# A change to a kernel

A Trainium2 kernel in Tile. Each change is traced through the code before it is run; then its result is given, and at the end why.

## The inputs

From the reference program:

~~~python
D_MODEL = 1024
BATCH = 1
SEQ = 256
DEPTH = 1
DEC_BATCH = 1
DEC_SEQ = 1024
PAST_LEN = 128
N_GROUPS = 4
D_POOL = D_MODEL
D_CONV = D_MODEL
D_FNET = D_MODEL
G_POOL = D_POOL // N_GROUPS
G_FNET = D_FNET // N_GROUPS
POOL_WINDOWS = (2, 4, 8, 16)
CONV_WIDTH = 31
CONV_PAD = CONV_WIDTH // 2
D_FF = 4 * D_MODEL
D_PLE = 256
N_BRANCH = 3
D_IN = D_POOL + 2 * D_CONV + D_FNET + N_BRANCH * D_MODEL
SPLITS = (D_POOL, D_POOL + 2 * D_CONV, D_POOL + 2 * D_CONV + D_FNET)
EPS = 1e-6
kernel_name = "hybrid_pool_conv_fourier_encoder"
_first_inputs = setup_inputs
_narrow_inputs = setup_inputs
~~~

The reference program's inputs, by name, type and shape:

~~~text
x_prompt: float32 [1, 256, 1024]
x_sample: float32 [1, 1024, 1024]
p_prompt: float32 [1, 1, 256, 256]
p_sample: float32 [1, 1, 1024, 256]
norm_mix_g: float32 [1, 1024]
w_in: float32 [1, 1024, 7168]
b_gate: float32 [1, 3072]
pool_w: float32 [1, 4, 256, 256]
pool_scale: float32 [1, 1024]
conv_w: float32 [1, 31, 1024]
conv_b: float32 [1, 1024]
conv_ln_g: float32 [1, 1024]
conv_ln_b: float32 [1, 1024]
conv_out_w: float32 [1, 1024, 1024]
fnet_w: float32 [1, 4, 256, 256]
w_o: float32 [1, 1024, 1024]
norm_ff_g: float32 [1, 1024]
w_ff1: float32 [1, 1024, 4096]
w_ff2: float32 [1, 4096, 1024]
norm_ple_g: float32 [1, 1024]
w_ple_gate: float32 [1, 1024, 1024]
w_ple_proj: float32 [1, 256, 1024]
final_norm_g: float32 [1024]
~~~

## The kernel

This version passes the check below. Parts that the changes do not touch are left out, as marked.

~~~python
from collections import deque
import numpy as np
import concourse.bass as bass
import concourse.tile as tile
from concourse import mybir
F32 = mybir.dt.float32
F32R = mybir.dt.float32r
AF = mybir.ActivationFunctionType
ALU = mybir.AluOpType
P = 128
KT = 8
S = 1024
R = 256
T = S + R
SLOT = 1288
WIDE = 1328
GAP = 15
TAPS = 31
CW = S + GAP + R
NB = ((0, 512), (512, 512), (1024, 256))
EW, OW = 642, 638
EPS = 1e-6
V_GMIX, V_GFF, V_GPLE, V_GFIN, V_BG, V_PS, V_CB, V_LG, V_LB, V_CWT = 0, 8, 16, 24, 32, 56, 64, 72, 80, 88
NV = V_CWT + KT * TAPS
NEDGE = 4 * 40
NCONST = NV + P + 10 + 1 + 4 + NEDGE
class Weights:
    def __init__(self, nc, pool, units):
        self.nc, self.pool, self.units = nc, pool, units
        self.raw, self.split = {}, {}
        self.loaded = self.prepared = self.at = 0
    def load(self, upto, parts=1):
        todo = []
        while self.loaded < min(upto, len(self.units)):
            i = self.loaded
            if self.units[i][1] is not None:
                self.raw[i] = self.pool.tile([P, 1024], F32, tag="wr", bufs=2, name=f"wr{i}")
# ... lines 38 to 46 left out
    def load_into(self, tiles):
        for t in tiles:
            self.nc.sync.dma_start(out=t[:, :1024], in_=self.units[self.loaded][1])
            self.raw[self.loaded] = t[:, :1024]
            self.loaded += 1
    def prepare_parts(self, parts):
        raw = self.raw.pop(self.prepared)
        hi, lo = self.operands()
        for c in range(0, 1024, 1024 // parts):
            cols = slice(c, c + 1024 // parts)
            self.nc.vector.tensor_copy(out=hi[:, cols], in_=raw[:, cols])
            self.nc.vector.tensor_tensor(out=lo[:, cols], in0=raw[:, cols], in1=hi[:, cols].bitcast(F32),
                                         op=ALU.subtract)
            yield
    def operands(self):
        i = self.prepared
        self.prepared += 1
        self.split[i] = tuple(self.pool.tile([P, 1024], F32R, tag=t, bufs=3, name=f"{t}{i}") for t in ("wh", "wl"))
        return self.split[i]
    def prepare(self, upto):
        nc = self.nc
        while self.prepared < min(upto, len(self.units)):
            i = self.prepared
            self.load(i + 1)
            raw = self.raw.pop(i)
            eng = self.units[i][0]
            hi, lo = self.operands()
            if eng in "dq":
                nc.vector.tensor_copy(out=hi, in_=raw)
            else:
                nc.scalar.activation(out=hi, in_=raw, func=AF.Copy)
            (nc.gpsimd if eng in "pq" else nc.vector).tensor_tensor(
                out=lo, in0=raw, in1=hi[:, :].bitcast(F32), op=ALU.subtract)
    def next(self, ahead=2, loads=3):
        i = self.at
        self.at += 1
        self.prepare(i + 1 + ahead)
        self.load(i + loads + ahead)
        return self.split.pop(i)
def trunk_tile(tc, nc, a):
    from contextlib import ExitStack
    with ExitStack() as ctx:
        _trunk(ctx, tc, nc, a)
def _trunk(ctx, tc, nc, a):
    cp = ctx.enter_context(tc.tile_pool(name="const", bufs=1))
    wp = ctx.enter_context(tc.tile_pool(name="wts", bufs=2))
    bp = ctx.enter_context(tc.tile_pool(name="big", bufs=1))
    dp = ctx.enter_context(tc.tile_pool(name="spill", bufs=1, space=bass.MemoryType.DRAM))
    pm = ctx.enter_context(tc.tile_pool(name="pm", bufs=2, space=bass.MemoryType.PSUM))
    pq = ctx.enter_context(tc.tile_pool(name="pq", bufs=2, space=bass.MemoryType.PSUM))
    ctx.enter_context(tc.manual_schedule(engines={mybir.EngineType.SP}))
    dve, act, pe, pool, sp = nc.vector, nc.scalar, nc.tensor, nc.gpsimd, nc.sync
    BUFS = dict(R=16, F=8, v=2, c=2, q=2, s=3)
    count = [0]
    def slot(tag, dt=F32, name="x"):
        count[0] += 1
        cols = WIDE if tag in "vc" else SLOT
        return bp.tile([P, cols], dt, tag=tag, bufs=BUFS[tag], name=f"{name}{count[0]}")
    def spill(cols, name):
        count[0] += 1
        return dp.tile([P, cols], F32, tag=f"{name}{count[0]}", name=f"d_{name}{count[0]}")
    def mm_psum():
        count[0] += 1
        return pm.tile([P, 1536], F32, tag="mm", name=f"mm{count[0]}")
    def sm_psum():
        count[0] += 1
        return pq.tile([P, 512], F32, tag="sm", name=f"sm{count[0]}")
    def f32(ap):
        return ap.bitcast(F32)
    cst = cp.tile([P, NCONST], F32, name="cst")
# ... lines 117 to 126 left out
    mean_col = cp.tile([P, 1], F32, name="mean_col")
    dve.memset(mean_col, 1.0 / 1024.0)
    def vec(base, i):
        return cst[:, base + i:base + i + 1]
    bg = deque()
    def pump(budget):
        while bg and budget > 0:
            try:
                budget -= next(bg[0])
            except StopIteration:
                bg.popleft()
    def drain():
        pump(1e9)
    def passes(ps, w, x, wc, xo, blocks, first, last, between=None):
        (wh, wl), (xh, xl) = w, x
        for n, (ww, xx) in enumerate(((wh, xh), (wh, xl), (wl, xh))):
            for po, xb, size in blocks:
                ins = pe.matmul(ps[:, po:po + size], ww[:, wc:wc + P], xx[:, xo + xb:xo + xb + size],
                                start=first and n == 0, stop=last and n == 2)
                if between:
                    next(between, None)
        return ins
    TB = tuple((b, b, n) for b, n in NB)
    def mtile(ps, w, xs, wcs, blocks=TB, xo=0, first=True, last=True):
        for j, (x, wc) in enumerate(zip(xs, wcs)):
            passes(ps, w, x, wc, xo, blocks, first and j == 0, last and j == len(xs) - 1)
    def split(src, tag, name, cols=T, lo_tag=None, eng=dve):
        hi = slot(tag, dt=F32R, name=name + "h")
        lo = slot(lo_tag or tag, dt=F32R, name=name + "l")
        act.activation(out=hi[:, :cols], in_=src[:, :cols], func=AF.Copy)
        eng.tensor_tensor(out=lo[:, :cols], in0=src[:, :cols], in1=f32(hi[:, :cols]), op=ALU.subtract)
        return hi, lo
    def token_rsqrt(ss, lo=0, hi=T):
        n = (hi - lo) // P
        pc = sm_psum()
        for _ in token_sums(pc, ss, lo, hi):
            pass
        return rsqrt_of(pc, n)
    def token_sums(pc, ss, lo=0, hi=T):
        for j in range((hi - lo) // P):
            pe.matmul(pc[:, j:j + 1], ss[:, lo + j * P:lo + (j + 1) * P], ones_col, start=True, stop=True)
            yield
    def rsqrt_of(pc, n):
        count[0] += 1
        c = cp.tile([P, 10], F32, tag="cmp", bufs=2, name=f"cmp{count[0]}")
        r = cp.tile([P, 10], F32, tag="cmr", bufs=2, name=f"cmr{count[0]}")
        dve.tensor_scalar(out=c[:, :n], in0=pc[:, :n], scalar1=1.0 / 1024.0, scalar2=EPS,
                          op0=ALU.mult, op1=ALU.add)
        pool.tensor_tensor(out=r[:, :n], in0=c[:, :n], in1=mhalf[:, :n], op=ALU.pow)
        return r
    def token_rows(r, dst, lo=0, hi=T, by_dma=True):
        n = (hi - lo) // P
        if by_dma:
# ... lines 180 to 182 left out
            rt = cp.tile([10, P], F32, tag="cmt", bufs=1, name=f"cmt{count[0]}")
            act.activation(out=rt[:n, :], in_=ps[:n, :P], func=AF.Copy)
            d = dp.tile([1, T], F32, tag=f"rt{count[0]}", name=f"d_rt{count[0]}")
# ... lines 186 to 195 left out
    def token_stat(ss, dst, by_dma=True):
        token_rows(token_rsqrt(ss), dst, by_dma=by_dma)
    def stat_steps(ss, dst, k0, k1):
        r = []
        return {k0: lambda: r.append(token_rsqrt(ss)), k1: lambda: token_rows(r[0], dst)}
# ... lines 201 to 222 left out
    def row_tile(name):
        count[0] += 1
        return cp.tile([P, T], F32, tag="rb", bufs=1, name=f"{name}_{count[0]}")
    W = Weights(nc, wp, units)
    K8 = [k * P for k in range(KT)]
    def pool_raw(b, tag):
        t = slot(tag, name="wpr")
        sp.dma_start(out=t[:, :1024], in_=a["w_pool"][b])
        return t
    PARTS = (slice(0, 512), slice(512, T)), (slice(0, T),)
# ... lines 233 to 243 left out
    F = []
    for k in range(KT):
        t = slot("F", name="xT")
        sp.dma_start(out=t[:, :T], in_=a["xT"][k])
# ... lines 248 to 253 left out
    ph, mw_t, mw_d, X = [], [], [], []
    ss = slot("c", name="ss")
    def square(k):
        if k == 0:
            act.activation(out=ss[:, :T], in_=F[k][:, :T], func=AF.Square)
        else:
            sq = slot("v", name="sq")
            if k == 1:
                pool.tensor_tensor(out=sq[:, :T], in0=F[k][:, :T], in1=F[k][:, :T], op=ALU.mult)
            else:
                act.activation(out=sq[:, :T], in_=F[k][:, :T], func=AF.Square)
            dve.tensor_tensor(out=ss[:, :T], in0=ss[:, :T], in1=sq[:, :T], op=ALU.add)
    def proj(ps, w, i, k, between=None):
        passes(ps, w, ph[k], k * 512 + (i % 4) * P, 0, TB, k == 0, k == 1, between)
    prj = {}
    def proj_out(i, ps):
        st = slot("R" if i < 5 else "s", name="prj")
        act.activation(out=st[:, :T], in_=ps[:, :T], func=AF.Copy)
        prj[i] = st
    def proj_spill(i):
        sp.dma_start(out=proj_d[:, i * T:(i + 1) * T], in_=prj.pop(i)[:, :T])
# ... lines 275 to 287 left out
    def channel_map_out(g, pm_, ps_):
        t = slot("cv"[g % 2], dt=F32R, name="mw")
        for src, h, l, n in ((pm_[:, :512], t[:, :512], t[:, 512:1024], 512),
                             (ps_[:4], mid[0][:4, g * 256:(g + 1) * 256], mid[1][:4, g * 256:(g + 1) * 256], 256)):
            act.activation(out=h, in_=src, func=AF.Copy)
            dve.tensor_tensor(out=l, in0=src, in1=f32(h), op=ALU.subtract)
        mw_t.append(t)
    def xn_scale(k):
        dve.scalar_tensor_tensor(out=F[k][:, :T], in0=F[k][:, :T], scalar=vec(V_GMIX, k), in1=rb,
                                 op0=ALU.mult, op1=ALU.mult)
    def pool_slots():
        return slot("R", dt=F32R, name="wph"), slot("R", dt=F32R, name="wpl")
    def pool_split(raw, hi, lo):
        dve.tensor_copy(out=hi[:, :1024], in_=raw[:, :1024])
        dve.tensor_tensor(out=lo[:, :1024], in0=raw[:, :1024], in1=f32(hi[:, :1024]), op=ALU.subtract)
    first_u = []
    def fold_step(g, h, eng=act):
        w, m = W.next(0, 1), wp[g // 2]
        ps = mm_psum()
        b = (g % 2) * 512
# ... lines 308 to 325 left out
        out = st[:, :1024].rearrange("p (n k j) -> p n k j", n=2, k=4)
        if eng is dve:
            dve.tensor_copy(out=out, in_=src)
        else:
# ... lines 330 to 332 left out
    def map_step(g, w):
        return g, *channel_map(g, w, sm_psum(), sm_psum()[:, :256])
    xnh = []
    def xn_hi(k):
        hi = slot("R", dt=F32R, name="xnh")
        xnh.append(hi)
        return act.activation(out=hi[:, :T], in_=F[k][:, :T], func=AF.Copy)
    def xn_lo(k, eng=dve):
        lo = slot("R", dt=F32R, name="xnl")
        ins = eng.tensor_tensor(out=lo[:, :T], in0=F[k][:, :T], in1=f32(xnh[k][:, :T]), op=ALU.subtract)
        X.append((xnh[k], lo))
        return ins
    E = mybir.EngineType
    with tc.manual_schedule(engines={E.PE, E.DVE, E.Activation, E.Pool}):
        steps = W.prepare_parts(2)
        for k in range(2):
            hi, lo = slot("R", dt=F32R, name="ph"), slot("R", dt=F32R, name="pl")
            next(steps)
            for cols in PARTS[k]:
                act.activation(out=hi[:, cols], in_=pt[k][:, cols], func=AF.Copy)
                dve.tensor_tensor(out=lo[:, cols], in0=pt[k][:, cols], in1=f32(hi[:, cols]), op=ALU.subtract)
            ph.append((hi, lo))
        for _ in steps:
            pass
        ct = slot("R", dt=F32R, name="ct")
        raws = [slot("R", name="wr") for _ in range(2)]
        wp = [pool_slots(), None]
        W.prepare(2)
        w = W.next(0, 1)
        pss = [mm_psum(), mm_psum()]
        for k, blocks, inner in ((0, TB[:1], 1), (0, TB[1:], 1), (1, TB, 0)):
# ... lines 364 to 376 left out
        square(2)
        pool.dma_start(out=ct[:, :1156], in_=a["dft"][4][:, :1156])
        proj_out(1, pss[1])
        square(3)
        W.load_into(raws)
        def proj_tile(i):
            ps = mm_psum()
            proj(ps, w, i, 0)
            proj(ps, w, i, 1)
            return ps
# ... lines 387 to 389 left out
        proj_out(3, proj_tile(3))
        w = W.next(0, 0)
        ps = proj_tile(4)
        square(6)
# ... lines 394 to 420 left out
        mid = [slot("q", dt=F32R, name="mid") for _ in range(2)]
        wf = W.next(0, 1)
        channel_map_out(*map_step(0, wf))
        fold_step(0, 0)
# ... lines 425 to 432 left out
        xn_scale(0)
        wf = W.next(0, 1)
        channel_map_out(*map_step(2, wf))
        xn_hi(0)
# ... lines 437 to 465 left out
        xn_scale(6)
        xn_lo(5, pool)
        xn_hi(6)
        xn_lo(6)
# ... lines 470 to 472 left out
        for t in mw_t:
            mw_d.append(spill(1024, "mw"))
            sp.dma_start(out=mw_d[-1], in_=f32(t[:, :1024]))
        wu = [W.next(0, 3), W.next(0, 3)]
        pss_u = [mm_psum(), mm_psum()]
        for k in range(10):
            for n in range(2):
                j = k - 2 * n
                if 0 <= j < KT:
                    passes(pss_u[n], wu[n], X[j], K8[j], 0, TB, j == 0, j == KT - 1)
    msp_d = dp.tile([16, 1024], F32, tag="msp", name="d_msp")
    for n, t in enumerate((mid[0], mid[1], mid[0], mid[0])):
# ... lines 485 to 509 left out
        bufs = [slot("c", name="w1"), slot("c", name="w2")]
# ... lines 511 to 530 left out
    def pair(xs, blocks=TB, between=()):
        between = dict(between)
        ws = [W.next(), W.next(1)]
        pss = [mm_psum(), mm_psum()]
        for k in range(len(xs) + 2):
# ... lines 536 to 544 left out
    def single():
        w = W.next()
        ps = mm_psum()
        for j in range(KT):
            ins = passes(ps, w, X[j], K8[j], 0, TB, j == 0, j == KT - 1)
            if j in inside:
                with tc.issue_after(ins.ins):
                    inside.pop(j)()
        return ps
    def up_evac(i, ps):
        u = slot("v", name="up")
        for c0, c1 in ((0, 8), (1032, 1040), (1296, 1304)):
            pool.memset(u[:, c0:c1], 0.0)
        act.activation(out=u[:, 8:1032], in_=ps[:, :S], func=AF.Copy)
        act.activation(out=u[:, 1040:1296], in_=ps[:, S:T], func=AF.Copy)
        return u
    gate_d = []
    def gate(i):
        ps = single()
        st = slot("s", name="gt")
        act.activation(out=st[:, :T], in_=ps[:, :T], func=AF.Sigmoid, bias=vec(V_BG, i))
        d = spill(T, "gate")
        act.dma_start(out=d, in_=st[:, :T])
        gate_d.append(d)
    Z = []
    def zsplit(k):
        Z.append(split(F[k], "svcqFFFF"[k], "z", lo_tag="svcqFFFs"[k]))
        yield 1.4
    def fold_weights(g):
        p, m = slot("s", name="wf"), slot("s", name="wf")
        act.dma_start(out=p[:, :1024], in_=w_in[16 + 2 * g])
        act.dma_start(out=m[:, :1024], in_=w_in[17 + 2 * g])
        t = row_tile("wf")
        dve.tensor_tensor(out=t[:, :1024], in0=p[:, :1024], in1=m[:, :1024], op=ALU.add)
        yield 1.14
        dve.tensor_tensor(out=m[:, :1024], in0=p[:, :1024], in1=m[:, :1024], op=ALU.subtract)
        act.dma_start(out=folded[g], in_=t[:, :1024])
        act.dma_start(out=folded[4 + g], in_=m[:, :1024])
        yield 1.14
    fold_q = [fold(k) for k in range(KT)]
    for i, ps in enumerate(pss_u):
        bg.append(pooled(7 - i, up_evac(i, ps)))
# ... lines 587 to 589 left out
    for i in range(2, 8):
# ... lines 591 to 596 left out
        with tc.issue_after(last[0].ins), tc.issue_after(last[1].ins):
            pump(13)
    bg.extend(zsplit(k) for k in range(KT - 1))
    for i in range(2):
        gate(i)
        pump(13)
    bg.append(zsplit(KT - 1))
    drain()
    EB = ((0, 0, 322), (512, 322, 320))
    OB = ((0, 0, 320), (512, 320, 318))
    u_d = {}
    def u_evac(key, ps, blocks, cols):
# ... lines 609 to 613 left out
        if key == ("e", "sp"):
            d = dp.tile([16, EW], F32, tag="usp", name="d_usp")
# ... lines 616 to 621 left out
    for g in range(4):
        w = W.next()
        ps = mm_psum()
        mtile(ps, w, Z, K8, EB)
        u_evac(("e", g), ps, EB, EW)
    wh, wl = W.next()
    dve.tensor_copy(out=wh.rearrange("p (k j) -> p k j", k=KT)[:, :, 4:8],
                    in_=f32(wl.rearrange("p (k j) -> p k j", k=KT)[:, :, 0:4]))
    ps = mm_psum()
    for k in range(KT):
        for n in range(2):
            for po, xb, size in EB:
                pe.matmul(ps[:, po:po + size], wh[:, K8[k]:K8[k] + P], Z[k][n][:, xb:xb + size],
                          start=k == 0 and n == 0, stop=k == KT - 1 and n == 1)
    u_evac(("e", "sp"), ps, EB, EW)
    for g in range(4):
        w = W.next()
        ps = mm_psum()
        mtile(ps, w, Z, K8, OB, xo=EW)
        u_evac(("o", g), ps, OB, OW)
    C = [None] * 8
# ... lines 643 to 649 left out
        dve.tensor_scalar(out=acc[1][:, :CW], in0=v[:, 1:1 + CW], scalar1=wt(1), scalar2=None, op0=ALU.mult)
        yield .9
        for tap in range(2, TAPS):
            d = acc[tap % 2]
            dve.scalar_tensor_tensor(out=d[:, :CW], in0=v[:, tap:tap + CW], scalar=wt(tap), in1=d[:, :CW],
                                     op0=ALU.mult, op1=ALU.add)
            yield 1.48
        c = slot("F", name="vc")
        C[i] = c
        for o0, n, s0 in ((0, S, 0), (S, R, S + GAP)):
            dve.tensor_tensor(out=c[:, o0:o0 + n], in0=acc[0][:, s0:s0 + n], in1=acc[1][:, s0:s0 + n], op=ALU.add)
        yield 1.4
        if i == 0:
            t = slot("q", name="lsum")
            lsum.append(t)
            act.activation(out=t[:, :T], in_=c[:, :T], func=AF.Copy)
        else:
            t = lsum[0]
            dve.tensor_tensor(out=t[:, :T], in0=t[:, :T], in1=c[:, :T], op=ALU.add)
        yield 1.4
    SW, waiting, free = [], deque(), []
    def swish_splits():
        while free and waiting:
            SW.append(split(C[waiting.popleft()], "R", "sw"))
            yield 1.4
    def layernorm():
        t = lsum[0]
        mu = slot("v", name="mu")
        def mean():
            for b, n in NB:
                ps = sm_psum()
                pe.matmul(ps[:, :n], mean_col.to_broadcast([P, P]), t[:, b:b + n], start=True, stop=True)
                act.activation(out=mu[:, b:b + n], in_=ps[:, :n], func=AF.Copy)
        inside[6] = mean
        yield 1e9
        ss = slot("v", name="lss")
        for i in range(8):
            c = C[i]
            dve.tensor_tensor(out=c[:, :T], in0=c[:, :T], in1=mu[:, :T], op=ALU.subtract)
            yield 1.4
            if i == 0:
                act.activation(out=ss[:, :T], in_=c[:, :T], func=AF.Square)
            else:
                sq = slot("c", name="lsq")
                act.activation(out=sq[:, :T], in_=c[:, :T], func=AF.Square)
                dve.tensor_tensor(out=ss[:, :T], in0=ss[:, :T], in1=sq[:, :T], op=ALU.add)
                yield 1.4
        rb = row_tile("rb")
        inside.update(stat_steps(ss, rb, 2, 6))
        yield 1e9
        yield 1e9
        for i in range(8):
            c = C[i]
            dve.tensor_tensor(out=c[:, :T], in0=c[:, :T], in1=rb, op=ALU.mult)
            yield 1.4
            sg = slot("c", name="sw")
            act.activation(out=c[:, :T], in_=c[:, :T], func=AF.Identity, scale=vec(V_LG, i), bias=vec(V_LB, i))
            act.activation(out=sg[:, :T], in_=c[:, :T], func=AF.Sigmoid)
            dve.tensor_tensor(out=c[:, :T], in0=c[:, :T], in1=sg[:, :T], op=ALU.mult)
            yield 1.4
            waiting.append(i)
            yield from swish_splits()
    for i in range(8):
        pg = single()
        sg = slot("s", name="sg")
        act.activation(out=sg[:, :T], in_=pg[:, :T], func=AF.Sigmoid)
        pump(13.5)
        pa = single()
        v = slot("v", name="vp")
        for c0 in (0, GAP + S, GAP + S + GAP + R):
            pool.memset(v[:, c0:c0 + GAP], 0.0)
        dve.tensor_tensor(out=v[:, GAP:GAP + S], in0=pa[:, :S], in1=sg[:, :S], op=ALU.mult)
        dve.tensor_tensor(out=v[:, 2 * GAP + S:2 * GAP + T], in0=pa[:, S:T], in1=sg[:, S:T], op=ALU.mult)
        bg.append(conv(i, v))
        pump(12)
        for n in range(2 if i < 7 else 0):
            gate(2 + 2 * i + n)
            pump(13.5)
    bg.append(layernorm())
    for i in range(16, 24):
        gate(i)
        if i == 23:
            free.append(True)
            bg.appendleft(swish_splits())
        pump(13.5)
    drain()
    def reload(d, tag="s", name="rl", cols=T, dt=F32):
        t = slot(tag, dt=dt, name=name)
        (pool if dt == F32R else sp).dma_start(out=t[:, :cols], in_=d)
        return t
    X = SW
    M = [None] * 8
    D = [None] * 4
    def dft_load(i, tag):
        D[i] = slot(tag, dt=F32R, name="dft")
        pool.dma_start(out=D[i], in_=a["dft"][i])
    def contribute(m, gt, product):
        if M[m] is None:
            M[m] = slot("F", name="m")
            product(M[m])
        else:
            product(gt)
            dve.tensor_tensor(out=M[m][:, :T], in0=M[m][:, :T], in1=gt[:, :T], op=ALU.add)
    def conv_out(m, ps, gt):
        contribute(m, gt, lambda d: dve.tensor_tensor(
            out=d[:, :T], in0=ps[:, :T], in1=gt[:, :T], op=ALU.mult))
    def pool_out(m, r, gt):
        contribute(m, gt, lambda d: dve.scalar_tensor_tensor(
            out=d[:, :T], in0=r[:, :T], scalar=vec(V_PS, m), in1=gt[:, :T], op0=ALU.mult, op1=ALU.mult))
    MW, UP = {}, {}
    def m_load(g):
        t = MW[g] = slot("v", dt=F32R, name="mw")
        pool.dma_start(out=t[:, :1024], in_=mw_d[g])
        pool.dma_start(out=t[:16, 1024:1280], in_=msp_d[:, g * 256:(g + 1) * 256])
    def u_load(par, g):
        UP[(par, g)] = reload(u_d[(par, g)], "c", "u" + par, 2 * (EW if par == "e" else OW), F32R)
    def usp_load():
        nonlocal usp
        usp = slot("R", dt=F32R, name="usp")
        pool.dma_start(out=usp[:16, :EW], in_=u_d[("e", "sp")])
    usp = None
    PAIRS = ((("e", 0), ("e", 128)), (("e", 256), ("e", 384)), (("e", 512), ("o", 0)),
             (("o", 127), ("o", 254)), (("o", 382), ("o", 510)))
    def channel_dft(g, loc):
        ue, uo = UP[("e", g)], UP.pop(("o", g))
        mw = MW[g]
        for j, pair in enumerate(PAIRS):
            ps = sm_psum()
            t = slot("R", dt=F32R, name="pp")
            for q, (par, c0) in enumerate(pair):
                out = ps[:, q * 256:(q + 1) * 256]
                u, width, mo = (ue, EW, 0) if par == "e" else (uo, OW, 256)
                for z, (uu, mm) in enumerate(((0, mo), (0, 512 + mo), (width, mo))):
                    pe.matmul(out, u[:, uu + c0:uu + c0 + P], mw[:, mm:mm + 256],
                              start=z == 0, stop=par == "o" and z == 2)
                if par == "e":
                    pe.matmul(out, usp[:16, c0:c0 + P], mw[:16, 1024:1280], start=False, stop=True)
                loc[(par, c0)] = ((t, q * 256), (t, 512 + q * 256))
            act.activation(out=t[:, :512], in_=ps[:, :512], func=AF.Copy)
            dve.tensor_tensor(out=t[:, 512:1024], in0=ps[:, :512], in1=f32(t[:, :512]), op=ALU.subtract)
            if j == 2 and g == 0:
                last_tokens(g, loc, sm_psum()[:, :4])
            if j == len(PAIRS) - 1 and g < 3:
                u_load("o", g + 1)
            yield
    def last_tokens(g, loc, ps):
        ue, mw = UP.pop(("e", g)), MW.pop(g)
        for ct in range(2):
            out = ps[:, 2 * ct:2 * ct + 2]
            for z, (uu, mm) in enumerate(((0, 0), (0, 512), (EW, 0))):
                pe.matmul(out, mw[:, mm + ct * P:mm + (ct + 1) * P], ue[:, uu + EW - 2:uu + EW],
                          start=z == 0, stop=False)
            pe.matmul(out, mw[:16, 1024 + ct * P:1024 + (ct + 1) * P], usp[:16, EW - 2:EW],
                      start=False, stop=True)
        if g < 3:
            u_load("e", g + 1)
        count[0] += 1
        last = loc["last"] = cp.tile([P, 8], F32, tag="last", bufs=2, name=f"last{count[0]}")
        if g == 0:
            last_evac(last, ps)
    def last_evac(last, ps):
        for ct in range(2):
            dve.tensor_tensor(
                out=last[:, 4 * ct:4 * ct + 4].rearrange("p (i s) -> p i s", i=2),
                in0=ps[:, 2 * ct:2 * ct + 2, None].to_broadcast([P, 2, 2]), in1=last_scale, op=ALU.mult)
    ungated, gated = deque(), deque()
    def gate_mult(eng):
        m, y, gt = ungated.popleft()
        eng.tensor_tensor(out=y[:, :T], in0=y[:, :T], in1=gt[:, :T], op=ALU.mult)
        gated.append((m, y))
    def gate_add():
        m, y = gated.popleft()
        dve.tensor_tensor(out=M[m][:, :T], in0=M[m][:, :T], in1=y[:, :T], op=ALU.add)
    def position_dft(m, loc):
        g, ct = divmod(m, 2)
        gt = reload(gate_d[16 + m])
        ps = mm_psum()
        def tab(i, o0, n):
            return D[i][:, o0:o0 + n], D[i + 1][:, o0:o0 + n]
        def terms(out, *ts):
            for j, (key, (hi, lo)) in enumerate(ts):
                (th, oh), (tl, ol) = loc[g][key]
                for n, (t, off, c) in enumerate(((th, oh, hi), (tl, ol, hi), (th, oh, lo))):
                    pe.matmul(out, t[:, off + ct * P:off + (ct + 1) * P], c,
                              start=j == 0 and n == 0, stop=j == len(ts) - 1 and n == 2)
        terms(ps[:, 0:258], (("e", 0), tab(0, 0, 258)), (("e", 128), tab(0, 258, 258)))
        yield
        terms(ps[:, 1024:1280], (("e", 256), tab(2, 0, 256)), (("e", 384), tab(2, 256, 256)))
        yield
        if ct == 1 and g < 3:
            last_tokens(g + 1, loc[g + 1], ps[:, 260:264])
            yield
        terms(ps[:, 512:768], (("o", 127), tab(0, 516, 256)), (("o", 254), tab(0, 772, 256)))
        yield
        terms(ps[:, 768:1024], (("o", 382), tab(2, 512, 256)), (("o", 510), tab(2, 768, 256)))
        yield
        terms(ps[:, 1280:1536], (("e", 512), tab(2, 1024, 256)), (("o", 0), tab(0, 1028, 256)))
        yield
        be, bo = bs[:, 512 * ct:512 * ct + 256], bs[:, 512 * ct + 256:512 * ct + 512]
        act.activation(out=bs[:, 512 * ct:512 * ct + 512], in_=ps[:, 512:1024], func=AF.Copy)
        y = slot("s" if m == 7 else "q", name="y")
        if ct == 1 and g < 3:
            last_evac(loc[g + 1]["last"], ps[:, 260:264])
        add = [loc[g]["last"][:, 4 * ct + n:4 * ct + n + 1] for n in range(4)]
        for e in range(2):
            dve.scalar_tensor_tensor(out=y[:, 2 * e:512:4], in0=ps[:, e:256:2], scalar=add[e],
                                     in1=be[:, e::2], op0=ALU.add, op1=ALU.subtract)
            dve.scalar_tensor_tensor(out=y[:, 1020 + 2 * e:512:-4], in0=ps[:, 2 - e:256:2], scalar=add[e],
                                     in1=be[:, 2 - e::2], op0=ALU.add, op1=ALU.add)
        dve.tensor_tensor(out=y[:, 1:512:2], in0=ps[:, 1024:1280], in1=bo, op=ALU.subtract)
        dve.tensor_tensor(out=y[:, 1023:512:-2], in0=ps[:, 1024:1280], in1=bo, op=ALU.add)
        yield
        act.activation(out=y[:, 512:513], in_=ps[:, 256:257], func=AF.Identity, bias=add[0])
        for e in range(2):
            act.activation(out=y[:, S + e:T:2], in_=ps[:, 1280 + e:1536:2], func=AF.Identity, bias=add[2 + e])
        ungated.append((m, y, gt))
        yield
    steps = [("conv", 0), ("conv", 1)] + [("pool", 0), ("pool", 1)]
    steps += [s for m in range(2, 5) for s in (("conv", m), ("pool", 2 * m - 2), ("pool", 2 * m - 1))]
    steps += [("conv", m) for m in range(5, 8)]
    def step_load(kind, m):
        if kind == "conv":
            return reload(gate_d[8 + m], "s", "gt")
        return reload(pooled_d[m], "vc"[m % 2], "pl"), reload(gate_d[m], "q", "gt")
    loc = [{} for _ in range(4)]
    ahead = deque(step_load(*s) for s in steps[:2])
    for n, (kind, m) in enumerate(steps):
        if n + 2 < len(steps):
            ahead.append(step_load(*steps[n + 2]))
        now = ahead.popleft()
        if kind == "pool":
            pool_out(m, *now)
            continue
        if m == 5:
            m_load(0)
            m_load(1)
            u_load("e", 0)
            u_load("o", 0)
        if m == 7:
            first = channel_dft(0, loc[0])
            inside.update({0: lambda: (usp_load(), dft_load(0, "R")),
                           1: lambda: dft_load(1, "R"),
                           2: lambda: (dft_load(2, "R"), dft_load(3, "R"))})
            inside.update({k: lambda: next(first) for k in range(4, KT)})
        if m == 0:
            pss = pair(X)
        ps = pss[m] if m < 2 else single()
        if m < 7:
            conv_out(m, ps, now)
    X = []
    bs = row_tile("bs")
    with tc.manual_schedule(engines={E.PE, E.DVE, E.Activation, E.Pool}):
        for _ in first:
            pass
        dve.tensor_tensor(out=now[:, :T], in0=ps[:, :T], in1=now[:, :T], op=ALU.mult)
        gated.append((7, now))
        for g in range(3):
            if g < 2:
                m_load(g + 2)
            pos = [position_dft(2 * g + ct, loc) for ct in range(2)]
            chan = channel_dft(g + 1, loc[g + 1])
            for c in "0000C00C1C011C+1C111":
                if c == "+":
                    gate_mult(pool)
                    gate_add()
                else:
                    next(chan if c == "C" else pos[int(c)])
            for _ in chan:
                pass
            for _ in pos[1]:
                pass
            if g < 2:
                gate_mult(pool)
            gate_add()
        pos = [position_dft(6 + ct, loc) for ct in range(2)]
        X += [split(M[k], "R", "mg", eng=(pool, dve)[k]) for k in range(2)]
        gate_mult(pool)
        for _ in pos[0]:
            pass
        X += [split(M[2], "R", "mg")]
        for _ in pos[1]:
            pass
        gate_mult(dve)
        gate_mult(dve)
        while gated:
            gate_add()
    X += [split(M[k], "R", "mg") for k in range(3, KT)]
    H = [None] * 8
    ss = None
    def square_sum(i, ss, h, lo=0, hi=T, tag="v", sq_tag="q"):
        if ss is None:
            ss = slot(tag, name="hss")
            act.activation(out=ss[:, lo:hi], in_=h[:, lo:hi], func=AF.Square)
        else:
            sq = slot(sq_tag, name="hsq")
            act.activation(out=sq[:, lo:hi], in_=h[:, lo:hi], func=AF.Square)
            dve.tensor_tensor(out=ss[:, lo:hi], in0=ss[:, lo:hi], in1=sq[:, lo:hi], op=ALU.add)
        return ss
    def scaled_split(h, g, name):
        hi = slot("R", dt=F32R, name=name + "h")
        lo = slot("R", dt=F32R, name=name + "l")
        act.activation(out=hi[:, :T], in_=h[:, :T], func=AF.Copy, scale=g)
        dve.scalar_tensor_tensor(out=lo[:, :T], in0=h[:, :T], scalar=g, in1=f32(hi[:, :T]),
                                 op0=ALU.mult, op1=ALU.subtract)
        return hi, lo
    def h_evac(i, ps):
        nonlocal ss
        x = reload(a["xT"][i])
        H[i] = slot("F", name="h")
        dve.tensor_tensor(out=H[i][:, :T], in0=ps[:, :T], in1=x[:, :T], op=ALU.add)
        ss = square_sum(i, ss, H[i])
    for i, ps in enumerate(pair(X)):
        h_evac(i, ps)
    for i in range(2, 8):
        h_evac(i, single())
    X = [scaled_split(H[k], vec(V_GFF, k), "hn") for k in range(KT)]
    rb = row_tile("rb")
    stat = stat_steps(ss, rb, 2, 4)
    ss = None
    XP = []
    for j in range(8):
        hid = []
        pss = pair(X, between=stat) if j == 0 else []
        for i in range(4):
            if j == 0 and i < 2:
                ps = pss[i]
            else:
                ps = single()
            t = slot("s", name="ff")
            dve.scalar_tensor_tensor(out=t[:, :T], in0=ps[:, :T], scalar=0.0, in1=rb, op0=ALU.max, op1=ALU.mult)
            act.activation(out=t[:, :T], in_=t[:, :T], func=AF.Square)
            hi = slot(("v", "v", "c", "c")[i], dt=F32R, name="hh")
            lo = slot(("q", "q", "s", "s")[i], dt=F32R, name="hl")
            act.activation(out=hi[:, :T], in_=t[:, :T], func=AF.Copy)
            dve.tensor_tensor(out=lo[:, :T], in0=t[:, :T], in1=f32(hi[:, :T]), op=ALU.subtract)
            hid.append((hi, lo))
        for q in range(4):
            w = W.next()
            pss2 = [mm_psum(), mm_psum()]
            for ks in ((0, 1), (2, 3)) if q == 0 else ((0, 1, 2, 3),):
                for n in range(2):
                    mtile(pss2[n], w, [hid[k] for k in ks], [k * 256 + n * P for k in ks],
                          first=ks[0] == 0, last=ks[-1] == 3)
            for n in range(2):
                h = H[2 * q + n]
                dve.tensor_tensor(out=h[:, :T], in0=h[:, :T], in1=pss2[n][:, :T], op=ALU.add)
                if j == 7:
                    XP.append(scaled_split(h, vec(V_GPLE, 2 * q + n), "hp"))
                    ss = square_sum(2 * q + n, ss, h, tag="s", sq_tag="R" if q < 3 else "q")
    rb2 = slot("v", name="rb2")
    stat = stat_steps(ss, rb2, 2, 4)
    kept = {}
    fs = None
    def first_gate(i, ps, pj):
        nonlocal fs
        t = slot("s", name="pg")
        for po, xo, m in TB[:2]:
            dve.tensor_tensor(out=t[:, xo:xo + m], in0=ps[:, po:po + m], in1=rb2[:, xo:xo + m], op=ALU.mult)
        act.activation(out=t[:, :S], in_=t[:, :S], func=AF.Sigmoid)
        yield
        dve.tensor_tensor(out=t[:, :S], in0=t[:, :S], in1=pj[:, :S], op=ALU.mult)
        dve.tensor_tensor(out=H[i][:, :S], in0=H[i][:, :S], in1=t[:, :S], op=ALU.add)
        yield
        sq = slot("q", name="hsq")
        act.activation(out=sq[:, :S], in_=H[i][:, :S], func=AF.Square)
        yield
        if fs is None:
            fs = sq
        else:
            dve.tensor_tensor(out=fs[:, :S], in0=fs[:, :S], in1=sq[:, :S], op=ALU.add)
    pss = pair(XP, TB[:2], stat)
    for i in range(8):
        pj = slot("s", name="pj")
        act.dma_start(out=pj[:, :S], in_=proj_d[:, i * T:i * T + S])
        if i < 2:
            ps = pss[i]
        else:
            w = W.next() if i < 7 else W.next(0, 4)
            if i > 4:
                kept[i] = w
            ps = mm_psum()
            mtile(ps, w, XP, K8, TB[:2])
        steps = first_gate(i, ps, pj)
        if i < 7:
            for _ in steps:
                pass
        if i == 3:
            pj2 = [slot("c", name="pj") for _ in range(2)]
            for h in range(2):
                sp.dma_start(out=pj2[h][:, :4 * R].rearrange("p (k t) -> p k t", t=R),
                             in_=proj_d.rearrange("p (k t) -> p k t", t=T)[:, 4 * h:4 * h + 4, S:T])
    with tc.manual_schedule(engines={E.PE, E.DVE, E.Activation, E.Pool}):
        next(steps)
        wk = slot("v", name="wk")
        tk = slot("s", name="tk")
        order = (7, 6, 5, 0, 1, 2, 3, 4)
        fs2 = wk[:, :R]
        pss = {}
        def quarter(t, n):
            return t[:, (n % 4) * R:(n % 4 + 1) * R]
        def gate_a(n):
            t = quarter(tk, n)
            dve.tensor_tensor(out=t, in0=pss[n][:, :R], in1=rb2[:, S:T], op=ALU.mult)
            act.activation(out=t, in_=t, func=AF.Sigmoid)
        def gate_b(n):
            i = order[n]
            t = quarter(tk, n)
            h = H[i][:, S:T]
            dve.tensor_tensor(out=t, in0=t, in1=quarter(pj2[i // 4], i), op=ALU.mult)
            dve.tensor_tensor(out=h, in0=h, in1=t, op=ALU.add)
        def gate_c(n, eng, between=lambda: None):
            i = order[n]
            h = H[i][:, S:T]
            sq = wk[:, (1 + n % 4) * R:(2 + n % 4) * R] if n else fs2
            act.activation(out=sq, in_=h, func=AF.Square)
            between()
            if n:
                eng.tensor_tensor(out=fs2, in0=fs2, in1=sq, op=ALU.add)
            act.activation(out=quarter(hy[i // 4], i), in_=h, func=AF.Copy, scale=vec(V_GFIN, i))
        def out_first(i, eng):
            y = H[i][:, :S]
            if eng is dve:
                dve.scalar_tensor_tensor(out=y, in0=y, scalar=vec(V_GFIN, i), in1=rb[:, :S],
                                         op0=ALU.mult, op1=ALU.mult)
            else:
                eng.tensor_tensor(out=y, in0=y, in1=rb[:, :S], op=ALU.mult)
            sp.dma_start(out=a["yT"][i][:, :S], in_=y)
        by_dve = {4: (0, 1), 5: (2,), 6: (3,)}
        by_pool = {4: (4,), 7: (5,)}
        base = W.at
        for n, i in enumerate(order):
            w = kept[i] if i in kept else W.next(0, 1)
            if n == 3:
                r = token_rsqrt(fs, 0, S)
                W.prepare(base + 3)
            if n == 4:
                hy = [slot("q", name="hy") for _ in range(2)]
                token_rows(r, rb, 0, S, by_dma=False)
            pss[n] = mm_psum()
            mtile(pss[n], w, XP, K8, ((0, S, R),))
            if n > 1:
                gate_b(n - 2)
            for m in {4: (0, 1)}.get(n, (n - 3,) if n > 4 else ()):
                gate_c(m, pool)
            for k in by_dve.get(n, ()):
                out_first(k, dve)
            if n < 2:
                next(steps)
            if n == 7:
                gate_b(6)
                gate_c(5, dve)
                gate_c(6, dve, lambda: gate_a(7))
            else:
                gate_a(n)
            if n == 1:
                next(steps, None)
            if n == 0:
                W.load_into([slot("s", name="wr") for _ in range(2)])
            for k in by_pool.get(n, ()):
                out_first(k, pool)
            if n != 2:
                W.prepare(base + n + 1)
            if 0 < n < 3:
                k = 3 + n
                act.activation(out=H[k][:, :S], in_=H[k][:, :S], func=AF.Copy, scale=vec(V_GFIN, k))
        gate_b(7)
        gate_c(7, dve)
        out_first(6, dve)
        r = token_rsqrt(fs2, 0, R)
        out_first(7, dve)
        token_rows(r, rb, S, T, by_dma=False)
        for q in (2, 3, 0, 1):
            y = hy[q // 2][:, (q % 2) * 2 * R:(q % 2 + 1) * 2 * R].rearrange("p (k t) -> p k t", t=R)
            dve.tensor_tensor(out=y, in0=y, in1=rb[:, None, S:T].to_broadcast([P, 2, R]), op=ALU.mult)
            (sp, act)[q % 2].dma_start(out=a["yT"][2 * q:2 * q + 2, :, S:T].rearrange("k p t -> p k t"), in_=y)
def _round12(x):
    m, e = np.frexp(x.astype(np.float32).astype(np.float64))
    return np.ldexp(np.round(m * 4096.0) / 4096.0, e).astype(np.float32)
def _dft_tables():
    t = np.zeros((5, P, SLOT), np.float64)
    s = np.arange(P)[:, None].astype(np.float64)
    pi = np.pi
    def put(i, o, v):
        t[i, :, o:o + v.shape[1]] = v
    e = np.arange(258)[None, :]
    d = np.arange(256)[None, :]
    odd = 2 * d + 1
# ... lines 1137 to 1169 left out
        def factor(size, t):
            cnt = min(t + h - 1, size - 1) - max(t - h, 0) + 1
            return win / cnt
# ... lines 1173 to 1178 left out
def _layout(i):
    f = np.float32
    def unit(w, m):
        return w.reshape(KT, P, m, P).transpose(2, 1, 0, 3).reshape(m, P, KT * P)
    out = {}
    out["xT"] = np.ascontiguousarray(np.concatenate([i["x_sample"][0], i["x_prompt"][0]], 0).T).reshape(KT, P, T)
    out["pT"] = np.ascontiguousarray(np.concatenate([i["p_sample"][0, 0], i["p_prompt"][0, 0]], 0).T).reshape(2, P, T)
    w = i["w_in"][0]
# ... lines 1187 to 1206 left out
    def cols_of(v, n):
        return v.reshape(n, P).T
    cst = [cols_of(i[n], m) for n, m in (
        ("norm_mix_g", 8), ("norm_ff_g", 8), ("norm_ple_g", 8), ("final_norm_g", 8), ("b_gate", 24),
        ("pool_scale", 8), ("conv_b", 8), ("conv_ln_g", 8), ("conv_ln_b", 8))]
    cst.append(i["conv_w"][0].reshape(TAPS, KT, P).transpose(2, 1, 0).reshape(P, KT * TAPS))
    cst += [np.eye(P, dtype=f), np.full((P, 10), -0.5, f), np.ones((P, 1), f),
            np.broadcast_to(np.array([1 / 512, -1 / 512, 1 / 256, -1 / 256], f), (P, 4)),
# ... lines 1215 to 1218 left out
def kernel(**inputs):
    import concourse.bacc as bacc
    from concourse.bass_utils import run_bass_kernel_spmd
    arrays = _layout({k: np.asarray(v) for k, v in inputs.items()})
    nc = bacc.Bacc("TRN2", target_bir_lowering=False, num_devices=1)
    aps = {k: nc.dram_tensor(f"in_{k}", v.shape, F32, kind="ExternalInput").ap() for k, v in arrays.items()}
    aps["yT"] = nc.dram_tensor("out_yT", (KT, P, T), F32, kind="ExternalOutput").ap()
    with tile.TileContext(nc) as tc:
        trunk_tile(tc, nc, aps)
    res = run_bass_kernel_spmd(nc, [{f"in_{k}": v for k, v in arrays.items()}], core_ids=[0])
    y = res.results[0]["out_yT"].reshape(1024, T)
    return (np.ascontiguousarray(y[:, S:].T).reshape(1, R, 1024), np.ascontiguousarray(y[:, :S].T).reshape(1, S, 1024))
~~~

## The check

Each version is built for the chip and then run in the instruction-level simulator with its race detector on. The run must end, and the outputs must be finite and agree with the reference within bounds. A version can fail by a data race, a semaphore race, a deadlock, NaN or inf, wrong values, a read of memory that it has not written, or a refusal by the build. The simulator fills memory that was never written with NaN and refuses most reads of bytes that still belong to an earlier tile. Tile gives a tile its slot at its first write; tiles of one tag take their slots in the order in which the code first writes them, while other ready work may be reordered; a deadlock over slots is found when the kernel is built.

## Change 1, to the kernel above

~~~diff
--- before.py
+++ after.py
@@ -847,7 +847,7 @@
         yield
         be, bo = bs[:, 512 * ct:512 * ct + 256], bs[:, 512 * ct + 256:512 * ct + 512]
         act.activation(out=bs[:, 512 * ct:512 * ct + 512], in_=ps[:, 512:1024], func=AF.Copy)
-        y = slot("s" if m == 7 else "q", name="y")
+        y = slot("R" if m == 6 else "q", name="y")
         if ct == 1 and g < 3:
             last_evac(loc[g + 1]["last"], ps[:, 260:264])
         add = [loc[g]["last"][:, 4 * ct + n:4 * ct + n + 1] for n in range(4)]
@@ -916,24 +916,29 @@
                     next(chan if c == "C" else pos[int(c)])
             for _ in chan:
                 pass
-            for _ in pos[1]:
-                pass
+            if g == 2:
+                X += [split(M[k], "R", "mg", eng=(dve, pool)[k]) for k in range(2)]
+            next(pos[1])
+            gate_mult(pool)
             if g < 2:
-                gate_mult(pool)
-            gate_add()
+                gate_add()
         pos = [position_dft(6 + ct, loc) for ct in range(2)]
-        X += [split(M[k], "R", "mg", eng=(pool, dve)[k]) for k in range(2)]
+        for _ in range(6):
+            next(pos[0])
+        X += [split(M[2], "R", "mg")]
+        gate_add()
+        next(pos[0])
         gate_mult(pool)
-        for _ in pos[0]:
-            pass
-        X += [split(M[2], "R", "mg")]
-        for _ in pos[1]:
-            pass
-        gate_mult(dve)
-        gate_mult(dve)
-        while gated:
-            gate_add()
-    X += [split(M[k], "R", "mg") for k in range(3, KT)]
+        for _ in range(6):
+            next(pos[1])
+        X += [split(M[3], "R", "mg")]
+        gate_add()
+        next(pos[1])
+        gate_mult(pool)
+    X += [split(M[k], "R", "mg") for k in range(4, 6)]
+    gate_add()
+    gate_add()
+    X += [split(M[k], "R", "mg") for k in range(6, KT)]
     H = [None] * 8
     ss = None
     def square_sum(i, ss, h, lo=0, hi=T, tag="v", sq_tag="q"):
~~~

### Trace

1. The hunks, in order.
 - Hunk 1: the tag of tile `y` in `position_dft`. For m = 6 it moves from "q" (bufs 2) to "R" (bufs 16). For m = 7 it moves from "s" (bufs 3) to "q". Both are [P, 1288] tiles.
 - Hunk 2a, end of the `for g` loop: `for _ in pos[1]` becomes one `next(pos[1])`; at g = 2 the splits of M[0] and M[1] (four R tiles) come before it, with engines (dve, pool); `gate_mult(pool)` runs for every g; `gate_add()` only for g < 2.
 - Hunk 2b, tail: pos[0] and pos[1] advance by 6 and then 1; the splits of M[2], M[3] and the `gate_add`/`gate_mult` calls are interleaved; `gate_mult(dve)` becomes pool. The splits of M[4..7] and two `gate_add()` calls are outside the manual schedule.

2. Do the counted `next` calls match the yields? `position_dft` yields after terms 1, 2, (the last_tokens branch, if `ct == 1 and g < 3`), terms 3, 4, 5, the first evacuation, and the append. That is 7 yields, or 8 with the branch. In "0000C00C1C011C+1C111" there are 4+2+1 = 7 zeros and 1+2+1+3 = 7 ones, with 5 C. So pos[0] reaches its append, and pos[1] (8 yields) stops after its evacuation; `next(pos[1])` is the 8th and runs `ungated.append((m, y, gt))`. In the tail g = 3, so both have 7 yields: 6 + 1. No StopIteration arises and no step is skipped.

3. Do the two deques pop the right channel tiles? `gated` starts as [7 (now)].
 - g = 0: "+" multiplies 0 and adds 7; the end multiplies 1 and adds 0. gated = [1].
 - g = 1: "+" multiplies 2 and adds 1; the end multiplies 3 and adds 2. gated = [3].
 - g = 2: "+" multiplies 4 and adds 3; the end multiplies 5 with no add. gated = [4, 5].
 - Tail: add 4, multiply 6, gated = [5, 6]; add 5, multiply 7, gated = [6, 7]. After the block: add 6 and add 7.
 The entry (7, now) and y of m = 7 are two separate contributions to M[7], both added once. Every `popleft` finds an entry.

4. Is each M[k] complete when it is split? M[0] was added at the end of g = 0, M[1] at g = 1 "+": both precede the g = 2 split. M[2] was added at the end of g = 1 and M[3] at g = 2 "+". M[4] and M[5] are added in the tail before `range(4, 6)`. M[6] and M[7] get the two adds printed before `range(6, KT)`. Outside the manual block Tile may reorder, but the add writes M[6] and the split reads it, a dependency it tracks. X is appended in the order 0..7, which `pair(X)` indexes. Values hold.

5. R slots, the main worry: can seven tiles be placed early? At the g = 2 splits the candidates are usp, D[0..3], the five pp tiles of loc[2] and the five of loc[3]. SW (16 tiles) was last read by the m = 7 `single()`. The order of ones puts terms 5 of m = 5 at the 6th one, so the PE reads of loc[2] are all issued before the splits. usp is last read by `last_tokens(3)`, in the 3rd step of m = 5, and by `channel_dft(3)`, exhausted by `for _ in chan`. Alive for later work: D (4) + loc[3] (5) = 9, leaving 7. First writes in code order are M0h, M0l, M1h, M1l, y6, M2h, M2l: exactly 7. The total is tight but fits, and no release waits on a later instruction.

6. And M[3]? `split(M[3])` follows six steps of m = 7, whose fifth holds the last `terms`. After those PE reads D and loc[3] (9 slots) free up. M3h and M3l take two. All of these PE instructions precede in code and do not depend on M[3]'s split.

7. The final R count: sixteen X tiles plus y6 is 17 against 16. Would M7l wait for ever? With M0..M5 (12) and y6, 13 slots are held; M6h, M6l, M7h make 16; M7l needs y6's slot. y6's last reader is `gate_add` of 6, which needs only the pool multiply and M[6], and the split of M[6] already depends on it. That add therefore runs before M7l, and the slot comes free.

8. The q tag. y4 and y5 hold both slots; y7 is next. y5 itself waits for y3's add, at g = 2 "+", before its write in the 7th one. y7's first DVE write is in the sixth step of pos[1]; the add of 4 stands earlier on DVE. It waits on the pool multiply of 4 from "+". Closed. The later `hsq` tiles need y5 and y7 released, by the adds of 5 and 7.

9. The s tag. gt6 needs gt3's slot (multiplied at the end of g = 1), and gt7 needs gt4's (multiplied at g = 2 "+"). y7 has left s, so the next claimants, the `reload(a["xT"][i])` tiles, wait on gt5..gt7, whose multiplies are all on Pool without any dependence on those loads.

10. Cross-engine cycles in the manual block.
 - ACT: M0h, M1h, then y5's last pieces, bs for m = 6, M2h, y6's last pieces, bs for m = 7, M3h, y7's last pieces.
 - DVE: M0l, y6 writes, M2l, add 4, y7 writes, M3l, add 5.
 - Pool: M1l, multiply 5, 6, 7.
 - PE: terms of 6, then of 7.
 M0h waits for earlier PE reads only. y6 waits for M1l's first write (Pool, after M1h) and bs (ACT, earlier than M2h). Multiply 5 waits for y5's pieces, which follow M1h. Add 5 waits for multiply 5, which precedes multiply 6 on Pool. Each edge points backward in code order, so there is no cycle.

11. PSUM: two "mm" buffers. ps of m = 6 needs m = 4's, whose last ACT read came in the seventh zero; ps of m = 7 needs m = 5's, whose last ACT read is after M1h, with no dependence on m = 7. `pair(X)` then waits for m = 6 and 7, both evacuated inside the block.

12. Operand legality. The Trainium skill's PSUM page bars GpSimd from PSUM; the pool operations read M, hi, y and gt, all SBUF. Pool writing an F32R `lo` now serves k = 1 with the same operand kinds. y columns written: evens and odds of 0..511, column 512, 513..1023 by the reversed steps, and 1024..1279 by `y[:, S + e:T:2]`. So `y[:, :T]` is fully written before the multiply, whichever slot holds it. bs half ct = 0 for m = 6 overwrites what DVE read for m = 4, tracked by the same tile.

13. The left-out parts (`pair`, `load`) consume X after all eight splits and nothing printed relies on the old tags. The riskiest new access is y6 in R beside six early X tiles. It is closed by usp's last use in `last_tokens(g + 1, loc[g + 1], ps[:, 260:264])` and loc[2]'s last use in terms 5, which leave seven slots for seven tiles, and by add 6 standing before M[6]'s split. No fault was found; the forecast is that the version passes.

Verdict before the run: it passes the check (chance of passing: 90 in 100).

### Result

The version passed the check.

## Why change 1 passed

A near version deadlocked:

~~~text
DeadlockException: Deadlock detected!
Tile wh80_7635 (needed by I-7637, InstTensorCopy from kernel.py::75) is waiting for a slot of tag 'wh' of pool 'wts' (bufs=3); all of that tag's slots are held by wh77_6611, wh78_6692, wh79_7470.
Tile y514_7385 (needed by I-7386, InstTensorScalarPtr from kernel.py::855) is waiting for a slot of tag 'q' of pool 'big' (bufs=2); all of that tag's slots are held by y495_7232, y507_7330.
Tile mm530_7476 (needed by I-7478, InstMatmult from kernel.py::144) is waiting for a slot of tag 'mm' of pool 'pm' (bufs=2); all of that tag's slots are held by mm513_7353, mm518_7402.
[cut]
~~~

From that version to this one:

~~~diff
--- before.py
+++ after.py
@@ -848,5 +848,5 @@
         be, bo = bs[:, 512 * ct:512 * ct + 256], bs[:, 512 * ct + 256:512 * ct + 512]
         act.activation(out=bs[:, 512 * ct:512 * ct + 512], in_=ps[:, 512:1024], func=AF.Copy)
-        y = slot("s" if m == 7 else "q", name="y")
+        y = slot("R" if m == 6 else "q", name="y")
         if ct == 1 and g < 3:
             last_evac(loc[g + 1]["last"], ps[:, 260:264])
@@ -927,4 +927,5 @@
             next(pos[0])
         X += [split(M[2], "R", "mg")]
+        gate_add()
         next(pos[0])
         gate_mult(pool)
@@ -932,5 +933,4 @@
             next(pos[1])
         X += [split(M[3], "R", "mg")]
-        gate_add()
         gate_add()
         next(pos[1])
~~~

The place most likely to break is the "q" tag, `BUFS` 2, in the manual block, where DVE keeps code order. After the `for g` loop y4 and y5 hold both slots. y4 is released by the `gate_add()` of m = 4, which this change puts behind `if g < 2`, so it now falls in the tail. In the original kernel that add ran at the end of g = 2, before m = 6 wrote y.

In the near version m = 6 takes y from "q" and writes it in the sixth `next(pos[0])`, with both adds after the M[3] split. Its message has `y514_7385` waiting for "q", held by `y495_7232` and `y507_7330`: by creation order, likely y6 waiting on y4 and y5. The write waits for an add that follows it on DVE. `mm530_7476`, held by `mm513_7353` and `mm518_7402`, is likely `pair(X)` behind the unfinished m = 6 and m = 7.

`slot("R" if m == 6 else "q", name="y")` takes y6 out of "q". It moves y7 in, so one `gate_add()` goes before the six steps of `pos[1]`. That add alone would not help, since y6's write still precedes it (not run).

The rule, slots by first write against in-order release, comes from the message and the code.

On a chip. No chip run of this version is shown, and a pass in the simulator leaves that open.

The trace in hindsight. Step 8 decided it: y7 needs y4's "q" slot, and "the add of 4 stands earlier on DVE". Step 5 supplied the other half, counting 9 live "R" tiles and 7 first writes against 16, which makes room for y6. Recounted, the 7 and 8 yields of step 2, the deque of step 3, the 17 against 16 of step 7, the engine orders of step 10 and the y columns of step 12 all agree with the code. Two slips change nothing: in step 10 M0h waits not only for PE reads but also for the add of 0 on DVE, which is earlier too, and in step 13 `load` fills weight tiles and does not consume X. The trace did not say that the change had delayed the add of 4 past y6's write; with the add there, y6 had to leave "q". Step 13 sets the left-out `pair` and `load` aside without resting on them. The pass settles the tight "R" count for the build.

To carry over. When a change delays the instruction that releases a slot inside a manually ordered block, check for each later first write of that tag that needs that slot, no other being free, that the release stands earlier on the same engine or, where it is on another engine, does not wait on that write, and recount the tag that receives any tile moved to avoid it.
